# A change to a kernel

A Trainium2 kernel in Tile. Each change is traced through the code before it is run; then its result is given, and at the end why.

## The inputs

From the reference program:

~~~python
D_MODEL = 1024
BATCH = 1
SEQ = 512
DEPTH = 1
DEC_BATCH = 8
DEC_SEQ = 4
PAST_LEN = 4096
PAGE_SIZE = 128
N_META = 16
N_HEADS = 8
QK_NOPE_DIM = 64
QK_ROPE_DIM = 32
V_HEAD_DIM = 64
Q_RANK = 256
KV_RANK = 256
CONV_CH = 512
CONV_WIDTH = 31
D_FF = 2816
ROPE_THETA = 10000.0
EPS = 1e-6
Q_BLOCK = 128
ATTN_WIDTH = N_HEADS * V_HEAD_DIM
MIX_WIDTH = ATTN_WIDTH + CONV_CH
Q_HEAD_DIM = QK_NOPE_DIM + QK_ROPE_DIM
IN_COLS = Q_RANK + KV_RANK + QK_ROPE_DIM + 2 * CONV_CH
SOFTMAX_SCALE = Q_HEAD_DIM ** -0.5
kernel_name = "hybrid_mla_conformer_conv_step"
_first_inputs = setup_inputs
_narrow_inputs = setup_inputs
~~~

The reference program's inputs, by name, type and shape:

~~~text
x_prompt: float32 [1, 512, 1024]
x_sample: float32 [8, 4, 1024]
cache_kv_latent: float32 [1, 320, 128, 256]
cache_k_rope: float32 [1, 320, 128, 32]
state_conv: float32 [1, 8, 30, 512]
page_table: int32 [8, 32]
meta_tokens: float32 [16, 1024]
ffn1_norm: float32 [1, 1024]
ffn1_w_gate: float32 [1, 1024, 2816]
ffn1_w_up: float32 [1, 1024, 2816]
ffn1_w_down: float32 [1, 2816, 1024]
mix_norm: float32 [1, 1024]
w_in: float32 [1, 1024, 1568]
q_norm: float32 [1, 256]
w_uq: float32 [1, 256, 768]
kv_norm: float32 [1, 256]
w_uk: float32 [1, 256, 8, 64]
w_uv: float32 [1, 256, 8, 64]
conv_w: float32 [1, 31, 512]
conv_b: float32 [1, 512]
conv_ln_g: float32 [1, 512]
conv_ln_b: float32 [1, 512]
attn_grp_norm: float32 [1, 512]
conv_grp_norm: float32 [1, 512]
w_out: float32 [1, 1024, 1024]
ffn2_norm: float32 [1, 1024]
ffn2_w_gate: float32 [1, 1024, 2816]
ffn2_w_up: float32 [1, 1024, 2816]
ffn2_w_down: float32 [1, 2816, 1024]
final_norm: float32 [1024]
~~~

## The kernel

This version passes the check below. Parts that the changes do not touch are left out, as marked.

~~~python
from contextlib import ExitStack
import concourse.bass as bass
import concourse.tile as tile
from concourse import mybir
from concourse._compat import with_exitstack
F32 = mybir.dt.float32
F32R = mybir.dt.float32r
I32 = mybir.dt.int32
AF = mybir.ActivationFunctionType
ALU = mybir.AluOpType
AX = mybir.AxisListType
D = 1024
KD = 8
FF = 2816
NF = 22
GROUPS = (8, 7, 7)
NP = 528
NS = 32
T = NP + NS
H2 = T // 2
HP2 = NP // 2
META = 16
NQ = T - META
HQ = NQ // 2
S0 = NQ - NS
H = 8
QT = 128
CW = 31
EPS = 1e-6
SCALE = 96.0 ** -0.5
NPOOL = 320
NEG = -1.0e30
PAD = CW - 1 - META
SEG = PAD + NP
GL = SEG + 8 * (CW - 1 + 4)
NORM0 = 12.5
NORM_LAT = 2.2
RS_LAT = 4.05
LAT_LAT = 1.5
SC_LAT = 4.41
PT_LAT = 0.82
US_LAT = 4.96
UP_LAT = 0.5
CS_LAT = 1.73
CN_LAT = 8.16
AN_LAT = 3.71
TAP_PACE = 0.75
PAGE_TIME = 6.62
AHEAD = 3
NEW_AT = 9
WORKERS = 2
PAGE_LAT = 2.04
WEIGHT_TIME = 0.0
LAST_W = 30
STEPS = "q0k1plr23ue4567"
PLAN = [c for c in STEPS if c not in "pe"]
QS_LAT = 1.23
QN_LAT = 2.12
QL_LAT = 0.96
QB_LAT = 1.7
QSPLIT = 10
BANKS = dict(mm=4, sa=2, nr=2)
BANK_OF = dict(mm="mm", nr="nr", sa="sa", pr="mm")
ENDS = [0, 0, 0, 1, 0, 0, 0, 0, 1, 1, 1, 1, 1, 1, 1, 1]
C_ID = 0
C_MASK = C_ID + 128
C_SMASK = C_MASK + 128
C_END = C_SMASK + 64
P_F1 = 0
P_MIX = 8
P_Q = 16
P_KV = 18
P_AG = 20
P_CG = 24
P_F2 = 28
P_FIN = 36
P_CB = 44
P_LG = 48
P_LB = 52
P_CWT = 56
P_END = P_CWT + 4 * CW
def v2(ap):
    return ap.rearrange("p (a b) -> p a b", a=2)
@with_exitstack
def kernel_body(
# ... lines 86 to 92 left out
    f1_d: bass.AP,
    f2_gu: bass.AP,
    f2_d: bass.AP,
    w_in_t: bass.AP,
    w_r_t: bass.AP,
# ... lines 98 to 113 left out
):
    nc = tc.nc
    PS = bass.MemoryType.PSUM
    const = ctx.enter_context(tc.tile_pool(name="const", bufs=1))
    arena = ctx.enter_context(tc.tile_pool(name="arena", bufs=8))
    tmp = ctx.enter_context(tc.tile_pool(name="tmp", bufs=8))
    wpool = ctx.enter_context(tc.tile_pool(name="wpool", bufs=3))
    small = ctx.enter_context(tc.tile_pool(name="small", bufs=2))
    dram = ctx.enter_context(tc.tile_pool(name="dram", bufs=1, space=bass.MemoryType.DRAM))
    ps_s = ctx.enter_context(tc.tile_pool(name="ps_s", bufs=1, space=PS))
    slots = {"hq": 4, "x": 8, "y": 8, "z": 5, "w": 4, "g": 4}
    def U(tag, shape, dt=F32, name="u"):
        return arena.tile(shape, dt, tag=tag, bufs=slots[tag], name=name)
    def Tm(shape=None, name="t"):
        return tmp.tile(shape or [128, T], F32, tag="t", bufs=10, name=name)
    def MM(name="mm", who="mm"):
        return [SS([128, 512], name, who) for _ in range(2)]
    turn = [t for t in BANKS for _ in range(BANKS[t])]
    def MF():
        out = []
        for _ in range(2):
            turn.append(turn.pop(0))
            out.append(ps_s.tile([128, 512], F32, tag=turn[-1], bufs=BANKS[turn[-1]], name="mm"))
        return out
    def halves(fn, dst, ps, *srcs, r=slice(0, 128), n=HQ):
        for a in range(2):
            c = slice(a * n, a * n + n)
            last = fn(dst[:, c], ps[a][r, 0:n], *(x[:, c] for x in srcs))
        return last.ins
    def SS(shape, name="ss", who="mm"):
        return ps_s.tile(shape, F32, tag=BANK_OF[who], bufs=BANKS[BANK_OF[who]], name=name)
    def v_mul(o, i, x):
        return nc.vector.tensor_tensor(out=o, in0=i, in1=x, op=ALU.mult)
    def s_copy(o, i):
        return nc.scalar.activation(out=o, in_=i, func=AF.Copy)
    def S1(name, n=1, who=""):
        return small.tile([128, n], F32, tag=f"s{n}{who if n == 1 else ''}", bufs={1: {"": 2, "a": 12}.get(who, 8), NS: 2, 256: 4}[n], name=name)
    cst = const.tile([128, C_END], F32, name="cst")
    par = const.tile([128, P_END], F32, name="par")
    ones_c = const.tile([128, 128], F32, name="ones_c")
    unit = const.tile([128, 128], F32R, name="unit")
    lowm = const.tile([128, 1], F32, name="lowm")
    hlb = const.tile([128, 4], F32, name="hlb")
    epsb = const.tile([128, 1], F32, name="epsb")
    pg_sb = const.tile([8, 32], I32, name="pg_sb")
    pr_sb = const.tile([128, 64], I32, name="pr_sb")
    ln_sb = const.tile([128, 1], I32, name="ln_sb")
    ident = cst[:, C_ID:C_ID + 128]
    def col(c):
        return par[:, c:c + 1]
    stream = []
    def add_w(ap, n):
        stream.append((ap, n))
    def add_ffn(gu, dn, apart=0):
        f0 = 0
        for nf in GROUPS:
            for f in range(f0, f0 + nf):
                add_w(gu[f], 2048)
            for d in range(KD - (apart if f0 + nf == NF else 0)):
                add_w(dn[d, :, 128 * f0:128 * (f0 + nf)], 128 * nf)
            f0 += nf
    add_ffn(f1_gu, f1_d)
    for c in PLAN:
        for ap, n in {"q": [(w_in_t[0], 1024), (w_in_t[1], 1024)],
                      "k": [(w_in_t[2], 1024)], "l": [(w_in_t[3], 1024)], "r": [(w_r_t, 512)],
                      "u": [(w_uq_t[0], 1024), (w_uq_t[1], 1024)]}.get(c) or [(w_in_t[4 + int(c, 16)], 1024)]:
            add_w(ap, n)
    add_w(w_uk_t, 1024)
    add_w(w_uv_t, 1024)
    for d, e in [(d, 1) for d in range(KD)] + [(d, 0) for d in range(KD)]:
        add_w(w_out_t[d, :, 512 * e:512 * e + 512], 512)
    add_ffn(f2_gu, f2_d, 2)
    subs = []
    for i, (ap, n) in enumerate(stream):
        for c0 in range(0, n, 512):
            subs.append((i, c0, min(512, n - c0)))
    first_sub = {}
    for j, (i, c0, n) in enumerate(subs):
        first_sub.setdefault(i, j)
    raws, splits = {}, {}
    st = {"dma": 0, "split": 0, "use": 0}
    def w_dma(upto):
        while st["dma"] < min(upto, len(subs)):
            i, c0, n = subs[st["dma"]]
            t = wpool.tile([128, n], F32, tag="wr", bufs=3, name="wr")
            nc.sync.dma_start(out=t, in_=stream[i][0][:, c0:c0 + n])
            raws[st["dma"]] = t
            dma_free[0] = max(dma_free[0], clock[0]) + n * WEIGHT_TIME
            st["dma"] += 1
    def w_split(upto):
        while st["split"] < min(upto, len(subs)):
            j = st["split"]
            n = subs[j][2]
            w_dma(j + 1)
            raw = raws.pop(j)
            hi = wpool.tile([128, n], F32R, tag="wh", bufs=3, name="wh")
            lo = wpool.tile([128, n], F32R, tag="wl", bufs=3, name="wl")
            nc.scalar.activation(out=hi, in_=raw, func=AF.Copy)
            nc.gpsimd.tensor_tensor(out=lo, in0=raw, in1=hi.bitcast(F32), op=ALU.subtract)
            splits[j] = (hi, lo)
            st["split"] += 1
            w_dma(j + 4)
    class Weights:
        def __init__(self):
            self.i = st["use"]
            self.j = first_sub[self.i]
            st["use"] += 1
        def at(self, c, n=128):
            j = self.j + c // 512
            c %= 512
            w_split(j + 1)
            hi, lo = splits[j]
            return hi[:, c:c + n], lo[:, c:c + n]
        def done(self, c):
            j = self.j + c // 512
            splits.pop(j)
            w_split(j + 4)
    def mm3(ps, wh, wl, xh, xl, n, first, last, m=128):
        for o, pairs in ((0, ((wh, xh), (wh, xl))), (1, ((wl, xh),))):
            for j, (w, x) in enumerate(pairs):
                for a in range(2):
                    nc.tensor.matmul(
                        out=ps[a][:m, 0:n],
                        lhsT=w,
                        rhs=x[:, a * n:(a + 1) * n],
                        start=first and o == 0 and j == 0,
                        stop=last and o == 1,
                    )
    class Ev:
        def __init__(self):
            self.at = None
            self.val = None
        def set(self, val=None, after=0.0):
            self.at = clock[0] + after
            self.val = val
        @property
        def ready(self):
            return self.at is not None and self.at <= clock[0]
    class Sleep:
        def __init__(self, us):
            self.us = us
    clock = [0.0]
# ... lines 256 to 258 left out
    def spawn(gen, prio):
        serial[0] += 1
        procs.append([prio, serial[0], clock[0], None, gen])
    def run():
        while procs:
            ready = []
            nxt = None
            for p in procs:
                if p[3] is not None:
                    if p[3].at is None:
                        continue
                    t = max(p[3].at, p[2])
                else:
                    t = p[2]
                if t <= clock[0]:
                    ready.append(p)
                elif nxt is None or t < nxt:
                    nxt = t
            if not ready:
                assert nxt is not None, "processes wait for each other"
                clock[0] = nxt
                continue
            p = min(ready, key=lambda q: (q[0], q[1]))
            p[3] = None
            try:
                y = next(p[4])
            except StopIteration:
                procs.remove(p)
                continue
            if isinstance(y, Ev):
                p[3] = y
            elif isinstance(y, Sleep):
                p[2] = clock[0] + y.us
            else:
                clock[0] += y
                p[2] = clock[0]
    last_rsqrt = [None]
    last_silu = [None]
    def rsqrt(ssums, oi, q, t0=0, site=0, scale=1.0, times=1.0):
        p1 = SS([128, q], "p1", "nr")
        for i, ssum in enumerate(ssums):
            for j in range(4):
                nc.tensor.matmul(
                    out=p1[32 * j:32 * j + 32, :], lhsT=ones_c[:, 0:32], rhs=ssum[:, t0 + q * j:t0 + q * j + q],
                    start=(i == 0), stop=(i == len(ssums) - 1), tile_position=(0, 32 * j),
                )
        scale *= (0.5, 2.0, 1.0)[oi]
        r = tmp.tile([128, 3, q], F32, tag="r", bufs=1, name="r")
# ... lines 307 to 312 left out
        rr = tmp.tile([128, q], F32R, tag="rr", bufs=1, name="rr")
        last_rsqrt[0] = nc.vector.scalar_tensor_tensor(out=rr, in0=r1, scalar=lowm[:, 0:1], in1=r0, op0=ALU.mult, op1=ALU.add)
        return rr
    def newton3(p1, r0, r1, rx, scale=1.0, times=1.0):
        x = rx
        i = r1.bitcast(I32)
        nc.vector.tensor_scalar(out=x, in0=p1, scalar1=scale, scalar2=EPS, op0=ALU.mult, op1=ALU.add)
        nc.vector.tensor_scalar(out=i, in0=x.bitcast(I32), scalar1=1, scalar2=None, op0=ALU.logical_shift_right)
        nc.vector.tensor_scalar(out=r0.bitcast(I32), in0=i, scalar1=-1.0, scalar2=1597463007.0, op0=ALU.mult, op1=ALU.add)
        for n in range(3):
            f = times if n == 2 else 1.0
            nc.vector.tensor_tensor(out=r1, in0=x, in1=r0, op=ALU.mult)
            nc.vector.scalar_tensor_tensor(out=r1, in0=r1, scalar=-0.5 * f, in1=r0, op0=ALU.mult, op1=ALU.mult)
            nc.vector.scalar_tensor_tensor(out=r0, in0=r1, scalar=1.5 * f, in1=r0, op0=ALU.add, op1=ALU.mult)
    def newton(p1, r0, r1, scale=1.0):
        nc.scalar.activation(out=r0, in_=p1, func=AF.Sqrt, scale=scale, bias=epsb[:, 0:1])
        nc.vector.reciprocal(out=r0, in_=r0)
        nc.vector.scalar_tensor_tensor(out=r1, in0=p1, scalar=EPS / scale, in1=r0, op0=ALU.add, op1=ALU.mult)
        nc.vector.scalar_tensor_tensor(out=r1, in0=r1, scalar=-0.5 * scale, in1=r0, op0=ALU.mult, op1=ALU.mult)
        nc.vector.scalar_tensor_tensor(out=r0, in0=r1, scalar=1.5, in1=r0, op0=ALU.add, op1=ALU.mult)
    def warm(n):
        ps = SS([128, 128], "warm")
        for _ in range(n):
            nc.tensor.matmul(out=ps, lhsT=ones_c, rhs=ones_c, start=True, stop=True)
    def spread(rb, r0):
        q = r0.shape[-1]
        for j in range(4):
            r = slice(32 * j, 32 * j + 2)
            p2 = SS([128, q], "p2", "nr")
            nc.tensor.matmul(out=p2, lhsT=unit[r], rhs=r0[r], start=True, stop=True, tile_position=(32 * j, 0))
            if j % 2 == 0:
                nc.scalar.activation(out=rb[:, q * j:q * j + q], in_=p2, func=AF.Copy)
            else:
                nc.vector.tensor_copy(out=rb[:, q * j:q * j + q], in_=p2)
    def rsqrt_proc(get_ssum, oi, ev, n=NQ, site=0, scale=1.0, times=1.0):
        q = n // 4
        r0 = rsqrt(get_ssum(), oi, q, 0, site, scale, times)
        yield 0.3
        yield Sleep(RS_LAT)
        rb = tmp.tile([128, n], F32, tag="rb", bufs=2, name="rb")
        spread(rb, r0)
        yield 0.95
        ev.set(rb)
    def rsqrt_after(us, get_ssum, oi, n, site):
        ev = Ev()
        def norm():
            yield Sleep(us)
            yield from rsqrt_proc(get_ssum, oi, ev, n, site)
        spawn(norm(), 0)
        return ev
    def square(part, after=None, pool=False):
        sq = Tm([128, part.shape[-1]], "sq")
        if pool:
            ins = nc.gpsimd.tensor_tensor(out=sq, in0=part, in1=part, op=ALU.mult)
        else:
            ins = nc.scalar.activation(out=sq, in_=part, func=AF.Square)
        if after is not None:
            tc.add_manual_dep(ins.ins, after.ins.name, mybir.DependencyInfo(
                mybir.DependencyClass.NoSync, mybir.DependencyReason.DATA), reason="the products wait for less")
        return sq
    def accumulate(s, part, after=None, pool=False):
        sq = square(part, after, pool)
        if s is not None:
            nc.vector.tensor_tensor(out=sq, in0=s, in1=sq, op=ALU.add)
        return sq
    hs = [None] * 4
    def hk(k):
        return hs[k // 2][:, k % 2]
    class Split:
        def __init__(self, gain, n):
            self.g = gain
            self.n = n
            self.x = [None] * KD
            self.ssum = None
            self.ev = None
        def feed(self, k, square=True):
            xk = U("x", [128, 2, self.n], F32R, "xs")
            fed = nc.scalar.activation(out=xk[:, 0], in_=hk(k), func=AF.Copy, scale=col(self.g + k))
            nc.vector.scalar_tensor_tensor(
                out=xk[:, 1], in0=hk(k), scalar=col(self.g + k), in1=xk[:, 0].bitcast(F32), op0=ALU.mult, op1=ALU.subtract
            )
            self.x[k] = xk
            if square:
                self.square(k)
            return fed
        def square(self, k, after=None, pool=False):
            self.ssum = accumulate(self.ssum, hk(k), after, pool)
            if k == KD - 1 and self.g != P_FIN:
                self.ev = rsqrt_after(NORM0 if self.g == P_F1 else NORM_LAT, lambda: [self.ssum], 0, self.n, {P_F1: 0, P_MIX: 1, P_F2: 7}[self.g])
    class Evict:
        def __init__(self, ev, most=2):
            self.ev = ev
            self.most = most
            self.q = []
        def add(self, fn):
            self.q.append(fn)
            self.flush()
        def flush(self):
            if self.ev.ready:
                for fn in self.q:
                    fn()
                self.q = []
        def room(self):
            self.flush()
            if len(self.q) >= self.most:
                yield self.ev
                self.flush()
        def drain(self):
            if self.q:
                yield self.ev
                self.flush()
    anchors = []
    def late(inst):
        tc.add_manual_dep(inst.ins, (anchors.pop(0) if len(anchors) > 1 else anchors[0]).name, mybir.DependencyInfo(
            mybir.DependencyClass.Sync, mybir.DependencyReason.DATA), reason="not before the mixers come near")
        return inst
    def ffn(xs, hook, tail=None):
        ev = Evict(xs.ev, 1)
        n = xs.n // 2
        for gi, nf in enumerate(GROUPS):
            hid = []
            for f in range(nf):
                gu = []
                w = Weights()
                pair = [MF()]
                for kh in range(2):
                    for j in range(2):
                        if len(pair) == j:
                            yield from ev.room()
                            pair.append(MF())
                        for k in range(4 * kh, 4 * kh + 4):
                            mm3(pair[j], *w.at(1024 * kh + 512 * j + 128 * (k % 4)), xs.x[k][:, 0], xs.x[k][:, 1], n,
                                k == 0, k == KD - 1)
                            yield 0.715
                            ev.flush()
                        w.done(1024 * kh + 512 * j)
                def evict(pair=pair, gu=gu):
                    for j in range(2):
                        t = Tm([128, 2 * n], "gu")
                        halves(v_mul, t, pair[j], xs.ev.val, n=n)
                        if j == 0:
                            last_silu[0] = nc.scalar.activation(out=t, in_=t, func=AF.Silu)
                        gu.append(t)
                    x = U("y", [128, 2, 2 * n], F32R, "hid")
                    hv = Tm([128, 2 * n], "hv")
                    nc.vector.tensor_tensor(out=hv, in0=gu[0], in1=gu[1], op=ALU.mult)
                    nc.scalar.activation(out=x[:, 0], in_=hv, func=AF.Copy)
                    nc.gpsimd.tensor_tensor(out=x[:, 1], in0=hv, in1=x[:, 0].bitcast(F32), op=ALU.subtract)
                    hid.append(x)
                ev.add(evict)
            yield from ev.drain()
            if gi == len(GROUPS) - 1:
                xs.x = None
                table = nc.scalar.activation(out=S1("first"), in_=epsb, func=AF.Sqrt)
                tc.add_manual_dep(table.ins, last_silu[0].ins.name, mybir.DependencyInfo(
                    mybir.DependencyClass.NoSync, mybir.DependencyReason.DATA), reason="not before the last table is done with")
            for d in range(KD):
                if tail is not None and gi == len(GROUPS) - 1:
                    if d == 0:
                        ends = tail.load(128 * nf)
                    elif d == KD - 2:
                        yield from tail.run(ends, hid)
                        break
                ps = MF()
                w = Weights()
                for i in range(nf):
                    mm3(ps, *w.at(128 * i), hid[i][:, 0], hid[i][:, 1], n, i == 0, i == nf - 1)
                    if i % 4 == 3 or i == nf - 1:
                        w.done(128 * i)
                    yield 0.715
                last = halves(lambda o, i, x: nc.vector.scalar_tensor_tensor(
                    out=o, in0=i, scalar=0.5, in1=x, op0=ALU.mult, op1=ALU.add), hk(d), ps, hk(d), n=n)
                if gi > 0 and xs.n == T:
                    anchors.append(last)
                if gi == len(GROUPS) - 1:
                    hook(d)
    def proj(src, m=128, t0=0):
        w = Weights()
        ps = MM()
        for k in range(KD):
            mm3(ps, *w.at(m * k, m), src.x[k][:, 0, t0:T], src.x[k][:, 1, t0:T], (T - t0) // 2, k == 0, k == KD - 1, m)
            if (m * k + m) % 512 == 0:
                w.done(m * k)
            if k < KD - 1:
                yield 0.715
        return ps
    def latent_tile(src, ev, c, j, t0=0):
        yield from ev.room()
        ps = yield from proj(src, 128, t0)
        ev.add(lambda: halves(v_mul, c[:, j], ps, src.ev.val[:, t0:T], n=(T - t0) // 2))
        yield 0.715
    def latent_finish(c, gain, done):
        s = [square(c[:, j]) for j in range(2)]
        yield Sleep(LAT_LAT)
        ev = Ev()
        n = c.shape[-1]
        yield from rsqrt_proc(lambda: s, 1, ev, n, 2 if gain == P_Q else 3)
        s = None
        hi = U("z", [128, 2, n], F32R, "lh")
        lo = U("z", [128, 2, n], F32R, "ll")
        for j in range(2):
            nc.vector.scalar_tensor_tensor(
                out=c[:, j], in0=c[:, j], scalar=col(gain + j), in1=ev.val, op0=ALU.mult, op1=ALU.mult
            )
            nc.scalar.activation(out=hi[:, j], in_=c[:, j], func=AF.Copy)
            nc.vector.tensor_tensor(out=lo[:, j], in0=c[:, j], in1=hi[:, j].bitcast(F32), op=ALU.subtract)
        done.set((hi, lo), 4.0)
    glu = [None] * 4
    conv_in = [Ev() for _ in range(4)]
# ... lines 522 to 525 left out
    def acc(ct):
        return acc2[ct // 2][:, ct % 2]
    zs = []
    def conv_half(src, ev, j):
        yield from ev.room()
        ps = yield from proj(src)
        def evict():
            z = Tm(name="z")
            if j == 1:
                halves(v_mul, z, ps, src.ev.val, n=H2)
                nc.scalar.activation(out=z, in_=z, func=AF.Tanh, scale=0.5)
            else:
                halves(lambda o, i, x: nc.vector.scalar_tensor_tensor(out=o, in0=i, scalar=0.5, in1=x, op0=ALU.mult, op1=ALU.mult),
                       z, ps, src.ev.val, n=H2)
            zs.append(z)
        ev.add(evict)
        yield 0.715
    def conv_gate(ev, ct):
        yield from ev.drain()
        g = U("g", [128, GL], F32, "glu")
        seg = g[:, SEG:GL].rearrange("p (b s) -> p b s", b=8)
        nc.gpsimd.memset(g[:, 0:PAD], 0.0)
        late(nc.sync.dma_start(out=seg[:, :, 0:CW - 1], in_=state_t[:, ct]))
        nc.vector.scalar_tensor_tensor(
            out=g[:, PAD:SEG], in0=zs[1][:, 0:NP], scalar=1.0, in1=zs[0][:, 0:NP], op0=ALU.add, op1=ALU.mult
# ... lines 551 to 560 left out
    def scaled(a, gain, r, out=None):
        out = a if out is None else out
        nc.vector.scalar_tensor_tensor(out=out, in0=a, scalar=col(gain), in1=r, op0=ALU.mult, op1=ALU.mult)
        return out
    def split(a, eng, tag):
        o = U(tag, [128, 2, NQ], F32R, "mix")
        nc.scalar.activation(out=o[:, 0], in_=a, func=AF.Copy)
        eng.tensor_tensor(out=o[:, 1], in0=a, in1=o[:, 0].bitcast(F32), op=ALU.subtract)
        return o[:, 0], o[:, 1]
    def conv_proc():
        last_tap = None
        for ct in range(4):
# ... lines 573 to 589 left out
            for tp in range(CW):
                w = col(P_CWT + ct * CW + tp)
                if tp == 0:
                    first_tap = nc.vector.tensor_scalar(out=a[:, 0:S0], in0=g[:, 0:S0], scalar1=w, scalar2=col(P_CB + ct),
                                                        op0=ALU.mult, op1=ALU.add)
                    if last_tap is not None:
                        tc.add_manual_dep(first_tap.ins, last_tap.ins.name, mybir.DependencyInfo(
# ... lines 597 to 604 left out
    def conv_sum(ct):
        if ct == 1:
            csum[0] = U("g", [128, NQ], F32, "cs")
            nc.gpsimd.tensor_tensor(out=csum[0], in0=acc(0), in1=acc(1), op=ALU.add)
        elif ct > 1:
            nc.gpsimd.tensor_tensor(out=csum[0], in0=csum[0], in1=acc(ct), op=ALU.add)
# ... lines 611 to 623 left out
        ev = Ev()
# ... lines 625 to 637 left out
        ev = Ev()
# ... lines 639 to 648 left out
    qlat = const.tile([128, 2, 2, 128], F32, name="qlat")
    qbd = const.tile([128, 2, 128], F32, name="qbd")
    kr = const.tile([64, T], F32, name="kr")
# ... lines 652 to 654 left out
    ccs = const.tile([128, 2, NS], F32, name="ccs")
    ot = [None, None]
    o_acc = [const.tile([128, 256], F32, name=f"o_acc{g}") for g in range(2)]
# ... lines 658 to 660 left out
    NCHUNK = 16
    last_page = [None]
    def load_chunk(i, after=None):
# ... lines 664 to 666 left out
        rope = small.tile([128, 2, 128], F32, tag="rope", bufs=AHEAD + 1, name="rope")
        tiles = [U("w" if i % 3 == 0 and i <= LAST_W else "y", [128, 2, 512], F32, "page") for _ in range(4)]
        for pg in range(2):
# ... lines 670 to 681 left out
            for b in range(4):
                last_page[0] = nc.sync.dma_start(out=tiles[b][:, pg], in_=pool_c[bass.ds(vals[b], 1)].rearrange("o p c -> p (o c)")).ins
                if after is not None and pg == 0:
                    tc.add_manual_dep(last_page[0], after.name, mybir.DependencyInfo(mybir.DependencyClass.Sync, mybir.DependencyReason.DATA), reason="slots")
        dma_free[0] = max(dma_free[0], clock[0]) + PAGE_TIME
        chunks[i] = (rope, tiles, dma_free[0] + PAGE_LAT)
    def soft_update(g, s_ap, n, first):
        nm = S1("nm", 1, "a")
        p = S1("p", 256)
# ... lines 691 to 707 left out
        rope, tiles, _ = chunks[i]
        ps = SS([128, 2, 128], "sc", "sa")
# ... lines 710 to 718 left out
    def chunk_pt(p):
        pt = SS([128, 2, 128], "pt", "sa")
        for pg in range(2):
            nc.tensor.transpose(out=pt[:, pg], in_=p[:, 128 * pg:128 * pg + 128], identity=ident)
        pts = S1("pts", 256)
        nc.scalar.activation(out=pts, in_=pt.rearrange("p a b -> p (a b)"), func=AF.Copy)
        return pts
    def chunk_pv(i, pts, al):
        g = i // NCHUNK
        _, tiles, _ = chunks.pop(i)
# ... lines 729 to 738 left out
    def add_o(g, ob, al):
        if al is None:
            nc.vector.tensor_copy(out=o_acc[g], in_=ob)
        else:
            nc.vector.scalar_tensor_tensor(out=o_acc[g], in0=o_acc[g], scalar=al[:, 0:1], in1=ob, op0=ALU.mult, op1=ALU.add)
    def sample_new(g, first):
        ps = SS([128, NS], "sn", "sa")
        for kk in range(2):
# ... lines 747 to 763 left out
    def sample_end(g, done):
        rl = S1("rl", 1, "a")
        nc.vector.reciprocal(out=rl, in_=l_run[g])
        nc.vector.tensor_scalar(out=o_acc[g], in0=o_acc[g], scalar1=rl[:, 0:1], scalar2=None, op0=ALU.mult)
        yield Sleep(1.2)
        ps = SS([128, 2, 128], "ot", "sa")
        for kk in range(2):
            nc.tensor.transpose(out=ps[:, kk], in_=o_acc[g][:, 128 * kk:128 * kk + 128], identity=ident)
        ot[g] = Tm([128, 2, 128], "ot")
        nc.scalar.activation(out=ot[g], in_=ps, func=AF.Copy)
        yield 0.45
        done.set(None, 0.8)
# ... lines 776 to 836 left out
    at = [None, None]
    kp, vt = [None] * 4, [None] * 3
    def keys(j):
        return (0, META) if j == 0 else (META + QT * (j - 1), QT)
    def v_of(j, hd):
        r = slice(32 * (hd % 2), 32 * (hd % 2) + META) if j == 0 else slice(0, QT)
        c = 64 * (hd // 2) if j == 0 else 64 * hd
        return vt[j // 2][r, j % 2, c:c + 64]
# ... lines 845 to 881 left out
    def unit_scores(i, qp, p, t):
        nk = META + QT * (t + 1)
        out = []
        rl = small.tile([QT, 2, 64], F32, tag=f"dgl{i}", bufs=2, name="rl")
# ... lines 886 to 917 left out
        ps = SS([128, 2, QT], "pt0", "pr")
# ... lines 919 to 938 left out
    def unit_pv(p, t, ptss, rl):
        if at[p // 2] is None:
            at[p // 2] = U("z", [128, 2, NQ], F32, "at")
        ps = SS([128, QT], "po", "pr")
        for j in range(t + 2):
            for o in range(2):
                nc.tensor.matmul(out=ps[64 * o:64 * o + 64], lhsT=v_of(j, 2 * p + o),
                                 rhs=ptss[0][32 * o:32 * o + META] if j == 0 else ptss[1][o][:, j - 1],
                                 start=(j == 0), stop=(j == t + 1), tile_position=(32 * o if j == 0 else 0, 64 * o))
        nc.vector.tensor_tensor(out=at[p // 2][:, p % 2, QT * t:QT * t + QT], in0=ps, in1=rl, op=ALU.mult)
    def prompt_worker(i, qp, units, done):
        while units:
            p, t = units.pop(0)
# ... lines 952 to 962 left out
    hscr = dram.tile([128, KD, NQ], F32, name="hscr")
    def main():
        xs = Split(P_F1, T)
# ... lines 966 to 992 left out
        ev = Evict(mix.ev)
        cosT, sinT = U("g", [128, T], F32, "cosT"), U("g", [128, T], F32, "sinT")
        late(nc.sync.dma_start(out=cosT, in_=rope_t[:, 0]))
        late(nc.sync.dma_start(out=sinT, in_=rope_t[:, 1]))
# ... lines 997 to 1005 left out
        def queries():
            qc = lat["q"] = U("z", [128, 2, NQ], F32, "qc")
            for j in range(2):
                yield from latent_tile(mix, ev, qc, j, META)
            yield from ev.drain()
            spawn(sample_latent(qc[:, :, S0:NQ]), 0)
            for i in range(1, AHEAD):
                load_chunk(i)
# ... lines 1014 to 1066 left out
        def latents(j):
            if j == 0:
                lat["c"] = U("z", [128, 2, T], F32, "cc")
            yield from latent_tile(mix, ev, lat["c"], j)
        def prompt_latent():
            yield from ev.drain()
            spawn(latent_finish(lat.pop("q")[:, :, 0:S0], P_Q, q_ev), 0)
        def rotary():
            yield from ev.room()
            ps = yield from proj(mix, 64)
            yield 0.715
            ta, tb, t0 = Tm(name="ta"), Tm(name="tb"), Tm(name="t0")
            halves(v_mul, t0[0:64], ps, mix.ev.val[0:64], r=slice(0, 64), n=H2)
            nc.vector.tensor_tensor(out=ta[32:64], in0=t0[0:32], in1=sinT[0:32], op=ALU.mult)
            nc.vector.tensor_tensor(out=tb[32:64], in0=t0[32:64], in1=cosT[32:64], op=ALU.mult)
            nc.vector.tensor_tensor(out=kr[32:64], in0=ta[32:64], in1=tb[32:64], op=ALU.add)
            nc.vector.tensor_copy(out=krs, in_=kr[32:64, NP:T])
            nc.sync.dma_start(out=kr_t, in_=kr[32:64])
        qp = []
        def prompt_queries():
# ... lines 1087 to 1093 left out
            n = S0 // 2
            def uq(w, c0):
                ps = MM()
                for k in range(2):
                    mm3(ps, *w.at(512 * k + c0), qh[:, k], ql[:, k], n, k == 0, k == 1)
                return ps
# ... lines 1100 to 1108 left out
            for j in range(2):
# ... lines 1110 to 1116 left out
                for i in range(4):
                    hd = 4 * j + i
                    r0 = slice(32 * i, 32 * i + 32)
                    dst = qp[hd // 2][64:96, 0] if hd % 2 == 0 else qp[hd // 2][32:64, 1]
                    nc.gpsimd.tensor_tensor(out=dst, in0=t1[r0], in1=t2[r0], op=ALU.add)
                yield 1.35
            w.done(0)
            w.done(512)
        def latents_end():
            yield from ev.drain()
            spawn(latent_finish(lat["c"], P_KV, c_ev), 0)
            spawn(latents_out(), 0)
        def latents_out():
            yield c_ev
            cc = lat.pop("c")
            for j in range(2):
                nc.sync.dma_start(out=kv_t[:, j], in_=cc[:, j])
            ps = SS([32, 256], "cn")
            for kk in range(2):
                nc.tensor.transpose(out=ps[:, 128 * kk:128 * kk + 128], in_=cc[:, kk, NP:T], identity=ident)
            nc.vector.tensor_copy(out=cn, in_=ps)
            nc.vector.tensor_copy(out=ccs, in_=cc[:, :, NP:T])
            yield 0.45
            new_ev.set()
        spawn(conv_proc(), 0)
        steps = {"q": queries,  "p": prompt_latent, "k": lambda: latents(0), "l": lambda: latents(1), "r": rotary,
                 "u": prompt_queries, "e": latents_end}
        for c in STEPS:
            if c in steps:
                yield from steps[c]()
            else:
                yield from conv_half(mix, ev, int(c, 16) % 2)
                if int(c, 16) % 2:
                    yield from conv_gate(ev, int(c, 16) // 2)
        mix.x = None
        if not c_ev.ready:
            yield c_ev
        yield from prompt_kv(*c_ev.val)
        c_ev.val = None
        units = [(p, t) for p in range(4) for t in range(4)]
        p_done = [Ev() for _ in range(WORKERS)]
        for i in range(WORKERS):
            spawn(prompt_worker(i, qp, units, p_done[i]), 2)
        a_ev = Ev()
        mix_a = []
        def attn_norm():
            for e in p_done + [s_done]:
                yield e
            s = [square(at[j // 2][:, j % 2]) for j in range(4)]
            yield Sleep(AN_LAT)
            ev = Ev()
            yield from rsqrt_proc(lambda: s, 2, ev, site=6)
            s = None
            for j in range(4):
                mix_a.append(split(scaled(at[j // 2][:, j % 2], P_AG + j, ev.val), nc.vector, "y"))
            at[0] = at[1] = None
            a_ev.set(None, 2.0)
        spawn(attn_norm(), 0)
        def out_half(parts):
            ps = MM()
            w = Weights()
            for i in range(4):
                mm3(ps, *w.at(128 * i), *parts[i], HQ, i == 0, i == 3)
                if i == 3:
                    w.done(0)
                yield 0.715
            halves(lambda o, i, x: nc.vector.tensor_tensor(out=o, in0=i, in1=x, op=ALU.add), hk(d), ps, hk(d))
        yield conv_done
        yield w_free
        for j in range(4):
            hs[j] = U("w", [128, 2, NQ], F32, "h")
            nc.sync.dma_start(out=hs[j], in_=hscr[:, 2 * j:2 * j + 2, :])
        for d in range(KD):
            yield from out_half(conv_out)
        yield a_ev
        f2 = Split(P_F2, NQ)
        for d in range(KD):
            yield from out_half(mix_a)
            f2.feed(d)
        for i in range(4):
            conv_out[i] = None
        mix_a.clear()
        fin = Split(P_FIN, NQ)
        class Tail:
            def load(self, n):
                raw = [U("x", [128, n], F32, "er") for _ in range(2)]
                out = []
                for i in range(2):
                    nc.sync.dma_start(out=raw[i], in_=f2_d[KD - 2 + i, :, 128 * NF - n:])
                for i in range(2):
                    hi, lo = U("x", [128, n], F32R, "eh"), U("x", [128, n], F32R, "el")
                    nc.scalar.activation(out=hi, in_=raw[i], func=AF.Copy)
                    nc.gpsimd.tensor_tensor(out=lo, in0=raw[i], in1=hi.bitcast(F32), op=ALU.subtract)
                    out.append((hi, lo))
                return out
            def run(self, ends, hid):
                hg = Tm([128, 2, HQ], "hg"), U("x", [128, 3, HQ], F32, "hg")
                for a in range(2):
                    for k in range(2):
                        nc.scalar.activation(out=hg[a][:, k], in_=hk(k)[:, a * HQ:a * HQ + HQ], func=AF.Copy, scale=col(P_FIN + k))
                ps = [[SS([128, HQ], "mm") for _ in range(2)] for _ in range(2)]
                steps = [self.norm(a, ps[a], hg[a]) for a in range(2)]
                nf = len(hid)
                for a in range(2):
                    for i in range(2):
                        wh, wl = ends[i]
                        for f in range(nf):
                            w = slice(128 * f, 128 * f + 128)
                            for j, (w_, x) in enumerate(((wh, 0), (wh, 1), (wl, 0))):
                                nc.tensor.matmul(out=ps[a][i], lhsT=w_[:, w], rhs=hid[f][:, x, a * HQ:(a + 1) * HQ],
                                                 start=(f == 0 and j == 0), stop=(f == nf - 1 and j == 2))
                            if a == 1 and (i, f) in ((0, 4), (1, 3)):
                                next(steps[0])
                            yield 0.36
                        h = hk(KD - 2 + i)[:, a * HQ:a * HQ + HQ]
                        nc.vector.scalar_tensor_tensor(out=h, in0=ps[a][i], scalar=0.5, in1=h, op0=ALU.mult, op1=ALU.add)
                        sq = Tm([128, HQ], "sq")
                        nc.scalar.activation(out=sq, in_=h, func=AF.Square)
                        self.sq = getattr(self, "sq", []) + [sq]
                        if a == 1 and i == 0:
                            nc.scalar.activation(out=hg[1][:, 2], in_=h, func=AF.Copy, scale=col(P_FIN + KD - 2))
                for a in ENDS:
                    next(steps[a], None)
            def norm(self, a, ps, hg):
                c = slice(a * HQ, a * HQ + HQ)
                r0 = rsqrt([fin.ssum[:, c]] + self.sq[2 * a:2 * a + 2], 0, HQ // 4)
                yield
                rb = Tm([128, HQ], "rb")
                spread(rb, r0)
                y = Tm([128, 2, HQ], "y")
                nc.gpsimd.tensor_tensor(out=y, in0=hg[:, 0:2], in1=rb.unsqueeze(1).to_broadcast([128, 2, HQ]), op=ALU.mult)
                nc.scalar.dma_start(out=y_t[:, 0:2, c], in_=y)
                yield
                for k in range(2, KD):
                    if k % 2 == 0:
                        y = Tm([128, 2, HQ], "y")
                    if k == 6 and a == 1:
                        nc.gpsimd.tensor_tensor(out=y[:, 0], in0=hg[:, 2], in1=rb, op=ALU.mult)
                        yield
                        continue
                    ins = nc.vector.scalar_tensor_tensor(out=y[:, k % 2], in0=hk(k)[:, c], scalar=col(P_FIN + k), in1=rb,
                                                         op0=ALU.mult, op1=ALU.mult)
                    if a == 0 and k >= 4:
                        tc.add_manual_dep(ins.ins, last_rsqrt[0].ins.name, mybir.DependencyInfo(
                            mybir.DependencyClass.NoSync, mybir.DependencyReason.DATA), reason="the last norm comes first")
                    if k % 2 == 1:
                        nc.sync.dma_start(out=y_t[:, k - 1:k + 1, c], in_=y)
                    yield
        yield from ffn(f2, fin.square, Tail())
    nc.vector.memset(ones_c, 1.0 / 512)
    warm(12)
    nc.vector.memset(epsb, EPS)
    first = S1("first")
    nc.scalar.activation(out=first, in_=epsb, func=AF.Sqrt)
    nc.sync.dma_start(out=par, in_=params)
    nc.vector.tensor_scalar(out=unit, in0=ones_c, scalar1=512.0, scalar2=None, op0=ALU.mult)
    nc.vector.memset(lowm, -1.0)
    for j in range(4):
        nc.vector.memset(lowm[32 * j:32 * j + 1], 0.0)
    nc.vector.tensor_scalar(out=hlb, in0=par[:, P_LB:P_LB + 4], scalar1=0.5, scalar2=None, op0=ALU.mult)
    spawn(main(), 5)
    run()
_OUT_SHAPES = [(128, KD, NQ), (128, 2, T), (32, T), (128, 4, CW - 1), (128, 4, 8, CW - 1)]
def _constants():
    import numpy as np
    c = np.zeros((128, C_END), np.float32)
    c[:, C_ID:C_ID + 128] = np.eye(128, dtype=np.float32)
    half = 16
    inv = np.float32(10000.0) ** (-np.arange(half, dtype=np.float32) / np.float32(half))
    pos = np.concatenate([np.arange(NP), np.tile(4096 + np.arange(4), 8)]).astype(np.float32)
    ang = (pos[None, :] * inv[:, None]).astype(np.float32)
    cos, sin = np.cos(ang), np.sin(ang)
    rot = np.stack([np.tile(np.concatenate([cos, cos]), (4, 1)), np.tile(np.concatenate([-sin, sin]), (4, 1))], axis=1)
# ... lines 1290 to 1297 left out
def _layout(inputs):
    import numpy as np
    a = {k: np.asarray(v) for k, v in inputs.items()}
    def rows(w, n):
        return w.reshape(n, 128, -1).transpose(1, 0, 2)
    def vec(v):
        return v.reshape(-1, 128).T
# ... lines 1305 to 1312 left out
    for n in ("1", "2"):
        gu = np.stack([a[f"ffn{n}_w_gate"][0], a[f"ffn{n}_w_up"][0]])
        gu = gu.reshape(2, KD, 128, NF, 128).transpose(3, 0, 2, 1, 4)
        gu = gu.reshape(NF, 2, 128, 2, 512).transpose(0, 2, 3, 1, 4)
        out[f"f{n}_gu"] = gu.reshape(NF, 128, 2048)
        dn = a[f"ffn{n}_w_down"][0].reshape(NF, 128, KD, 128).transpose(2, 1, 0, 3)
        out[f"f{n}_d"] = dn.reshape(KD, 128, NF * 128)
    w_in = a["w_in"][0]
    swap = np.r_[16:32, 0:16]
# ... lines 1322 to 1324 left out
    out["w_in_t"] = np.stack([rows(w, KD).reshape(128, KD * 128) for w in order])
    wr = w_in[:, 512:544]
    out["w_r_t"] = rows(np.concatenate([wr[:, swap], wr], axis=1), KD).reshape(128, KD * 64)
    uq = a["w_uq"][0].reshape(256, H, 96)
    nope = uq[:, :, 0:64].reshape(256, 512)
# ... lines 1330 to 1348 left out
_INS = ["x_t", "consts", "rope_t", "params", "f1_gu", "f1_d", "f2_gu", "f2_d", "w_in_t", "w_r_t", "w_uq_t", "w_uk_t", "w_ukT",
        "w_uv_t", "w_out_t", "pool_c", "pool_r", "state_t", "pages", "pages_rep", "lane"]
def kernel(**inputs):
# ... lines 1352 to 1357 left out
    for name in _INS:
        arrays[f"in_{name}"] = laid[name]
        args.append(nc.dram_tensor(f"in_{name}", laid[name].shape, mybir.dt.from_np(laid[name].dtype), kind="ExternalInput").ap())
    for i, shape in enumerate(_OUT_SHAPES):
        args.append(nc.dram_tensor(f"out_{i}", shape, F32, kind="ExternalOutput").ap())
# ... lines 1363 to 1376 left out
~~~

## The check

Each version is built for the chip and then run in the instruction-level simulator with its race detector on. The run must end, and the outputs must be finite and agree with the reference within bounds. A version can fail by a data race, a semaphore race, a deadlock, NaN or inf, wrong values, a read of memory that it has not written, or a refusal by the build. The simulator fills memory that was never written with NaN and refuses most reads of bytes that still belong to an earlier tile. Tile gives a tile its slot at its first write; tiles of one tag take their slots in the order in which the code first writes them, while other ready work may be reordered; a deadlock over slots is found when the kernel is built. The race detector takes semaphore waits and drains, with what follows from them, as order. Queue order serves between TensorE's matmuls and transposes, except in the row-tile case below; on another engine it does not order a compute instruction's write after an earlier compute instruction's read, whatever the distance. It also counts as data races, when nothing orders them, two engines on one PSUM bank and 32-partition quadrant, reads included; two matmuls from different row tiles of one tiling mode into one bank and quadrant; and two Pool instructions in which different Q7 cores both read or both write the same 16 partitions, the cores being counted from each operand's start partition. A wait on an engine's compute instruction covers its earlier compute instructions. Most reads of SBUF or PSUM bytes last written under another tensor's name are refused, padding included.

## Change 1, to the kernel above

~~~diff
--- before.py
+++ after.py
@@ -14,6 +14,7 @@
 FF = 2816
 NF = 22
 GROUPS = (8, 7, 7)
+PLAIN = 3
 NP = 528
 NS = 32
 T = NP + NS
@@ -164,11 +165,11 @@
     stream = []
     def add_w(ap, n):
         stream.append((ap, n))
-    def add_ffn(gu, dn, apart=0):
+    def add_ffn(gu, dn, apart=0, plain=NF):
         f0 = 0
         for nf in GROUPS:
             for f in range(f0, f0 + nf):
-                add_w(gu[f], 2048)
+                add_w(gu[f], 2048 if f < plain else 0)
             for d in range(KD - (apart if f0 + nf == NF else 0)):
                 add_w(dn[d, :, 128 * f0:128 * (f0 + nf)], 128 * nf)
             f0 += nf
@@ -182,11 +183,14 @@
     add_w(w_uv_t, 1024)
     for d, e in [(d, 1) for d in range(KD)] + [(d, 0) for d in range(KD)]:
         add_w(w_out_t[d, :, 512 * e:512 * e + 512], 512)
-    add_ffn(f2_gu, f2_d, 2)
+    add_ffn(f2_gu, f2_d, 2, PLAIN)
     subs = []
     for i, (ap, n) in enumerate(stream):
         for c0 in range(0, n, 512):
             subs.append((i, c0, min(512, n - c0)))
+        if n == 0:
+            for m in range(7):
+                subs.append((i, m, 0))
     first_sub = {}
     for j, (i, c0, n) in enumerate(subs):
         first_sub.setdefault(i, j)
@@ -195,6 +199,15 @@
     def w_dma(upto):
         while st["dma"] < min(upto, len(subs)):
             i, c0, n = subs[st["dma"]]
+            if n == 0:
+                if c0 == 0:
+                    raws[i, "a"] = []
+                    for kh in range(2):
+                        t = U("x", [128, 2, 512], F32, "ra")
+                        nc.sync.dma_start(out=t, in_=stream[i][0][:, 1024 * kh:1024 * kh + 1024])
+                        raws[i, "a"].append(t)
+                st["dma"] += 1
+                continue
             t = wpool.tile([128, n], F32, tag="wr", bufs=3, name="wr")
             nc.sync.dma_start(out=t, in_=stream[i][0][:, c0:c0 + n])
             raws[st["dma"]] = t
@@ -205,6 +218,11 @@
             j = st["split"]
             n = subs[j][2]
             w_dma(j + 1)
+            if n == 0:
+                splits[j] = seven(*subs[j][0:2])
+                st["split"] += 1
+                w_dma(j + 8)
+                continue
             raw = raws.pop(j)
             hi = wpool.tile([128, n], F32R, tag="wh", bufs=3, name="wh")
             lo = wpool.tile([128, n], F32R, tag="wl", bufs=3, name="wl")
@@ -213,6 +231,37 @@
             splits[j] = (hi, lo)
             st["split"] += 1
             w_dma(j + 4)
+    def seven(i, m):
+        a = raws[i, "a"]
+        (a11, a21), (a12, a22) = ((t[:, j] for j in range(2)) for t in a)
+        s = raws.setdefault((i, "s"), {})
+        def total(name, x, y, op):
+            s[name] = wpool.tile([128, 512], F32, tag="wr", bufs=3, name="ws")
+            nc.vector.tensor_tensor(out=s[name], in0=x, in1=y, op=op)
+            return s[name]
+        if m == 0:
+            w = a11
+        elif m == 1:
+            w = total(1, a21, a22, ALU.add)
+        elif m == 2:
+            w = total(2, s.pop(1), a11, ALU.subtract)
+        elif m == 3:
+            w = total(4, a12, s.pop(2), ALU.subtract)
+        elif m == 4:
+            s.clear()
+            w = total(3, a11, a21, ALU.subtract)
+        elif m == 5:
+            s.clear()
+            w = a12
+        else:
+            w = a22
+            raws.pop((i, "a"))
+            raws.pop((i, "s"))
+        hi = wpool.tile([128, 512], F32R, tag="wh", bufs=3, name="wh")
+        lo = wpool.tile([128, 512], F32R, tag="wl", bufs=3, name="wl")
+        nc.scalar.activation(out=hi, in_=w, func=AF.Copy)
+        nc.vector.tensor_tensor(out=lo, in0=w, in1=hi.bitcast(F32), op=ALU.subtract)
+        return hi, lo
     class Weights:
         def __init__(self):
             self.i = st["use"]
@@ -224,6 +273,12 @@
             w_split(j + 1)
             hi, lo = splits[j]
             return hi[:, c:c + n], lo[:, c:c + n]
+        def product(self, m):
+            w_split(self.j + m + 1)
+            return splits[self.j + m]
+        def spent(self, m):
+            splits.pop(self.j + m)
+            w_split(self.j + m + 4)
         def done(self, c):
             j = self.j + c // 512
             splits.pop(j)
@@ -426,12 +481,106 @@
         tc.add_manual_dep(inst.ins, (anchors.pop(0) if len(anchors) > 1 else anchors[0]).name, mybir.DependencyInfo(
             mybir.DependencyClass.Sync, mybir.DependencyReason.DATA), reason="not before the mixers come near")
         return inst
-    def ffn(xs, hook, tail=None):
+    class Combos:
+        def __init__(self, xs):
+            self.xs = xs
+            self.n = xs.n // 2
+            self.at = {}
+        def split(self, k, names, src, tag):
+            t = U(tag, [128, 2, src.shape[-1]], F32R, "xc")
+            nc.scalar.activation(out=t[:, 0], in_=src, func=AF.Copy)
+            nc.vector.tensor_tensor(out=t[:, 1], in0=src, in1=t[:, 0].bitcast(F32), op=ALU.subtract)
+            for i, name in enumerate(names):
+                c = slice(i * self.n, i * self.n + self.n)
+                self.at[name, k] = t[:, 0, c], t[:, 1, c]
+        def steps(self):
+            n = self.n
+            late = []
+            for k in range(4):
+                x, sums = {}, {}
+                def norm(i, k=k, x=x):
+                    x[i] = Tm([128, 2 * n], "xn")
+                    nc.vector.scalar_tensor_tensor(out=x[i], in0=hk(k + 4 * i), scalar=col(self.xs.g + k + 4 * i),
+                                                   in1=self.xs.ev.val, op0=ALU.mult, op1=ALU.mult)
+                def add(i, j, a, b, op=ALU.subtract, x=x, sums=sums):
+                    if i not in sums:
+                        sums[i] = Tm([128, 2, n], "xt")
+                    nc.vector.tensor_tensor(out=sums[i][:, j], in0=a(), in1=b(), op=op)
+                def b(i, j, x=x):
+                    return lambda: x[i][:, j * n:j * n + n]
+                def t(i, j, sums=sums):
+                    return lambda: sums[i][:, j]
+                yield lambda: norm(0)
+                yield lambda: self.split(k, ["b11"], x[0][:, 0:n], "g")
+                yield lambda: norm(1)
+                yield lambda: (add(0, 0, b(0, 1), b(0, 0)), add(0, 1, b(1, 1), t(0, 0)))
+                yield lambda: self.split(k, ["t1", "t2"], sums[0].rearrange("p a b -> p (a b)"), "z" if k < 2 else "hq")
+                yield lambda: (add(1, 0, b(1, 1), b(0, 1)), add(1, 1, b(1, 0), t(0, 1)))
+                yield lambda: self.split(k, ["b21", "b22"], x[1], "z" if k < 2 else "hq")
+                yield lambda: (self.split(k, ["t3", "t4"], sums[1].rearrange("p a b -> p (a b)"), "x"), x.clear(), sums.clear())
+    def seven_unit(w, cb, n, hid):
+        def bank():
+            turn.append(turn.pop(0))
+            return ps_s.tile([128, n], F32, tag=turn[-1], bufs=BANKS[turn[-1]], name="mm")
+        def mm(m, ps, name, first):
+            wh, wl = w.product(m)
+            for k in range(4):
+                xh, xl = cb.at[name, k]
+                c = slice(128 * k, 128 * k + 128)
+                for j, (w_, x) in enumerate(((wh, xh), (wh, xl), (wl, xh))):
+                    nc.tensor.matmul(out=ps, lhsT=w_[:, c], rhs=x, start=first and k == 0 and j == 0, stop=k == 3 and j == 2,
+                                     skip_group_check=True)
+                yield 0.376
+            w.spent(m)
+        def snap(src):
+            s = Tm([128, n], "sn")
+            nc.scalar.activation(out=s, in_=src, func=AF.Copy)
+            return s
+        def add(out, a, b):
+            nc.vector.tensor_tensor(out=out, in0=a, in1=b, op=ALU.add)
+        b1, b2, b3 = bank(), bank(), bank()
+        g = Tm([128, 2 * n], "gu")
+        yield from mm(0, b1, "b11", True)
+        s1 = snap(b1)
+        yield from mm(1, b2, "t1", True)
+        s5 = snap(b2)
+        yield from mm(2, b1, "t2", False)
+        u2 = snap(b1)
+        yield from mm(3, b2, "b22", False)
+        add(g[:, n:], b2, u2)
+        u2 = None
+        yield from mm(4, b1, "t3", False)
+        add(b2, b1, s5)
+        s5 = None
+        yield from mm(5, b3, "b21", True)
+        add(g[:, 0:n], b3, s1)
+        s1 = b3 = None
+        last_silu[0] = nc.scalar.activation(out=g, in_=g, func=AF.Silu)
+        yield from mm(6, b1, "t4", False)
+        hv = Tm([128, 2 * n], "hv")
+        for a, ps in ((0, b1), (1, b2)):
+            c = slice(a * n, a * n + n)
+            nc.vector.tensor_tensor(out=hv[:, c], in0=g[:, c], in1=ps, op=ALU.mult)
+        x = U("y", [128, 2, 2 * n], F32R, "hid")
+        nc.scalar.activation(out=x[:, 0], in_=hv, func=AF.Copy)
+        nc.vector.tensor_tensor(out=x[:, 1], in0=hv, in1=x[:, 0].bitcast(F32), op=ALU.subtract)
+        hid.append(x)
+    def ffn(xs, hook, tail=None, plain=NF):
         ev = Evict(xs.ev, 1)
         n = xs.n // 2
+        cb = steps = None
+        f_all = 0
         for gi, nf in enumerate(GROUPS):
             hid = []
             for f in range(nf):
+                f_all += 1
+                if f_all > plain:
+                    yield from ev.drain()
+                    while steps is not None and (step := next(steps, None)) is not None:
+                        step()
+                    steps = xs.x = None
+                    yield from seven_unit(Weights(), cb, n, hid)
+                    continue
                 gu = []
                 w = Weights()
                 pair = [MF()]
@@ -445,7 +594,16 @@
                                 k == 0, k == KD - 1)
                             yield 0.715
                             ev.flush()
+                            if plain < NF and xs.ev.ready:
+                                if cb is None:
+                                    cb = Combos(xs)
+                                    steps = cb.steps()
+                                if (step := next(steps, None)) is not None:
+                                    step()
                         w.done(1024 * kh + 512 * j)
+                    if f_all == plain:
+                        for k in range(4 * kh, 4 * kh + 4):
+                            xs.x[k] = None
                 def evict(pair=pair, gu=gu):
                     for j in range(2):
                         t = Tm([128, 2 * n], "gu")
@@ -462,7 +620,7 @@
                 ev.add(evict)
             yield from ev.drain()
             if gi == len(GROUPS) - 1:
-                xs.x = None
+                xs.x = cb = None
                 table = nc.scalar.activation(out=S1("first"), in_=epsb, func=AF.Sqrt)
                 tc.add_manual_dep(table.ins, last_silu[0].ins.name, mybir.DependencyInfo(
                     mybir.DependencyClass.NoSync, mybir.DependencyReason.DATA), reason="not before the last table is done with")
@@ -1262,7 +1420,7 @@
                     if k % 2 == 1:
                         nc.sync.dma_start(out=y_t[:, k - 1:k + 1, c], in_=y)
                     yield
-        yield from ffn(f2, fin.square, Tail())
+        yield from ffn(f2, fin.square, Tail(), PLAIN)
     nc.vector.memset(ones_c, 1.0 / 512)
     warm(12)
     nc.vector.memset(epsb, EPS)
~~~

### Trace

1. The hunks, in the diff's order.
   - `PLAIN = 3`: how many second-FFN column tiles keep the old path.
   - `add_ffn(..., plain)`: from f = 3 on, `f2_gu[f]` enters the stream with n = 0.
   - `subs`: an n = 0 entry becomes seven records `(i, m, 0)`.
   - `w_dma`: record m = 0 loads two `[128, 2, 512]` tiles of arena tag "x" on the sync queue; the others only count.
   - `w_split`: such a record calls `seven`, then `w_dma(j + 8)`.
   - `seven`: sums in tag "wr" (3 slots), splits in "wh" and "wl" (3 each).
   - `product`, `spent`: index the seven records.
   - `Combos`: splits in "g", "z", "hq" and "x", temporaries in tmp tag "t".
   - `seven_unit`: three PSUM banks, "t" tiles, one "y".
   - `ffn`: the new branch, the steps, clearing of `xs.x`.
   - The last call passes `PLAIN`.

2. Do the blocks match the host layout? `gu.reshape(NF, 2, 128, 2, 512).transpose(0, 2, 3, 1, 4)` gives column order kh, j, 512. The tile of kh = 0 holds gate (a11) and up (a21) over the first four k; kh = 1 holds a12 and a22. The unpacking in `seven` agrees.

3. Is the arithmetic right? S1 = a21+a22, S2 = S1-a11, S4 = a12-S2, S3 = a11-a21. T1 = b12-b11, T2 = b22-T1, T3 = b22-b12, T4 = b21-T2.
   - b1 runs through a11·b11, then + S2·T2 (copied as `u2`), + S3·T3, + a22·T4, which is the up half 1.
   - b2 is S1·T1, then + S4·b22; adding `u2` gives the gate half 2.
   - `add(b2, b1, s5)` gives the up half 2, read before product 6 changes b1.
   - b3 + s1 is the gate half 1.

   All four outputs are right, with `norm` applying gain and rsqrt beforehand.

4. Do the later matmuls accumulate? b1 opens with `start=True` and continues with False. The Trainium skill's PSUM page says a first matmul clears the written bits of its bank and quadrants, and that later ones add where the bits are set. Each of b1, b2, b3 is a separate bank-sized tile of 272·4 = 1088 bytes, so no other group clears them. VectorE's write into b2 is fp32 and no matmul follows on it. In `add(b2, b1, s5)` only b1 is a PSUM input, which is legal.

5. Is `hk` read after the down products change it? The branch `f_all > plain` exhausts `steps` at f = 3, before group 0's down loop. The reads precede the updates in the code, and the dependency tracking orders them.

6. Do the arena slots hold? The new tiles are 2·544·4 = 4352 bytes in "z", "hq" and "x", 4096 for `ra`, and 2176 in "g" against GL = 814 columns, 3256 bytes. "x" and "z" already hold `[128, 2, 560]`, 4480 bytes. The first "hq" shape is in left-out lines and cannot be judged here. In "x", eight `xs` tiles are followed by four t3/t4 tiles, then `ra` pairs. The `xs` tiles end with the matmuls of f = 2, whose weights (records 8 to 11) are loaded before record 12's `ra`. Those matmuls need no t3/t4 tile, so no cycle shows in "x".

7. Does "t" block while t3/t4 waits? Up to four `sums[1]` tiles wait for "x", and `f2.ssum` may be kept as well. That leaves five of ten, and an eviction takes three. The eviction's operands do not depend on t3/t4; no cycle shows there.

8. The tag "wr" now serves two kinds of tile: `name="wr"` loads and `name="ws"` sums, with `bufs=3`. In a unit in the middle of a group, with first record J, `w_dma(j + 8)` at j = J reaches record J+7, which is the next unit's m = 0. That loads "x" tiles only, so "wr" carries just sums. At most S1 and S2, or S2 and S4, overlap there, and two slots suffice.

9. What changes at the last unit of group 0, f = 7? Records J to J+6 are its seven products; J+7 onward are the down weights, `128 * nf` = 1024 columns, two 512-column records each. Call them D0, D1 and so on. The preceding unit's last split, j = J-1, called `w_dma(J + 7)`, so records through J+6 are passed and D0 is not yet loaded.
   - j = J: `seven(i, 0)` uses a11 and needs no "wr". Then `w_dma(J + 8)` loads D0: first "wr" tile.
   - j = J+1: `total(1, a21, a22, ALU.add)` writes S1: second. Then `w_dma(J + 9)` loads D1: third.
   - j = J+2: `w = total(2, s.pop(1), a11, ALU.subtract)` writes S2: a fourth tile, which reads S1.

10. Which of the three slots can be freed for S2?
   - S1 is read by S2's own instruction, so its release waits for S2 to be written.
   - D0 is released after its split at j = J+7. That split writes a "wh" tile, and the tag's first writes follow code order: the "wh" tiles of m = 2 to m = 6 come before D0's. The one of m = 2 copies S2.
   - D1's split comes later still.

   `s.pop(1)` only drops a Python name; the subtraction still accesses S1.

11. Could reordering help? S2 cannot take a slot ahead of D1, because tiles of one tag are first written in code order: D0, S1, D1, S2. Other ready work may move, but D0's split is not ready, lacking its turn in "wh". Older "wr" tiles, such as the previous unit's S3, are released after their splits and do not count. The cycle is S2 → a "wr" slot → D0's split → m = 2's "wh" → S2, with S1 held by S2 itself.

12. Does any line limit the lookahead there? `w_dma` stops only at `min(upto, len(subs))`, and `n` at D0 is 512, so the new branch is skipped and a "wr" tile is allocated. Nothing tests for outstanding "wr" tiles. The ends of groups 1 and 2 have the same shape.

13. Weighing: the products, PSUM flags and layouts come out right. The slot cycle in "wr" at f = 7 of the second FFN follows from printed lines and holds on every schedule. It should be met when the kernel is built, before any value is computed. The forecast is a deadlock over slots.

Verdict before the run: it deadlocks (chance of passing: 4 in 100).

### Result

The version deadlocked.

~~~text
DeadlockException: Deadlock detected!
Tile ws_11471 (needed by I-11472, InstTensorTensor from kernel.py::240) is waiting for a slot of tag 'wr' of pool 'wpool' (bufs=3); all of that tag's slots are held by wr_11434, wr_11455, ws_11449.
Tile ra_12378 (needed by I-12379, InstDMACopy from kernel.py::207) is waiting for a slot of tag 'x' of pool 'arena' (bufs=8); all of that tag's slots are held by ra_11292, ra_11979, ra_12071, ra_12236, xc_10580, xc_10664, xc_10760, xc_10844.
If the tiles on a line above must be live at the same time, raise bufs= for their tag or give some of them another tag.
  line 1521, in kernel: with tile.TileContext(nc, schedule_with_timeline_sim=True) as tc:
~~~

## Trying a fix

Steps 9 to 11 found it: ws_11471 is S2, and its 'wr' slots hold wr_11434 (D0), wr_11455 (D1) and ws_11449 (S1). The wait of ra_12378 for 'x' likely follows from that stall. The fault is the new `w_dma(j + 8)`; down weights must follow S3.

~~~diff
--- before.py
+++ after.py
@@ -222,5 +222,5 @@
                 splits[j] = seven(*subs[j][0:2])
                 st["split"] += 1
-                w_dma(j + 8)
+                w_dma(j + 4)
                 continue
             raw = raws.pop(j)
~~~

At m = 3 the lookahead ends at record J+6; D0 loads at m = 4, after S3 is allocated. The 'wr' order becomes S1, S2, S4, S3, D0, and two slots serve the sums at all three group ends. 'x' holds four xc and at most four ra, exactly eight. No space is added. The remaining risk is a later fault in the units or tail that the build had not reached. Chance of passing: 72 in 100.

The patched version gave wrong values.

~~~text
output 0 (1, 512, 1024): relative error 9.536e-01 (under 2e-2 is asked for); farthest at (0, 18, 522): -6.310348987579346 for 7.19473934173584
output 1 (8, 4, 1024): relative error 9.598e-01 (under 2e-2 is asked for); farthest at (2, 0, 1022): 6.542516708374023 for -6.208090782165527
output 2 (1, 1, 528, 256): relative error 9.816e-07 (under 2e-2 is asked for); farthest at (0, 0, 114, 110): -7.15830135345459 for -7.158316135406494
output 3 (1, 1, 528, 32): relative error 9.698e-07 (under 2e-2 is asked for); farthest at (0, 0, 512, 17): -0.8339934945106506 for -0.8339893817901611
output 4 (1, 1, 30, 512): relative error 1.059e-06 (under 2e-2 is asked for); farthest at (0, 0, 23, 34): 1.9247881174087524 for 1.9247914552688599
output 5 (1, 8, 4, 256): relative error 9.725e-07 (under 2e-2 is asked for); farthest at (0, 2, 3, 250): 3.9579689502716064 for 3.9579567909240723
[cut]
~~~

### A second try, on top of the first

The first try cured the 'wr' deadlock, and the build now completes; wrong values, which the deadlock hid, show in outputs 0 and 1, while printed outputs 2 to 5 agree near 1e-6. The fault is in the second FFN's new weights. In `seven`, `((t[:, j] for j in range(2)) for t in a)` nests lazy generators. Unpacking takes both inner generators from the outer one before either runs, so both read its final `t`, the kh = 1 tile. Thus a11 becomes a12 and a21 becomes a22, which makes steps 2 and 3 fail. It also explains the first message: 'x' listed one ra per unit, since the kh = 0 tile was never read. The repair must bind each tile at once; an inner list does so. No other printed unpacking nests generators this way.

~~~diff
--- before.py
+++ after.py
@@ -234,5 +234,5 @@
     def seven(i, m):
         a = raws[i, "a"]
-        (a11, a21), (a12, a22) = ((t[:, j] for j in range(2)) for t in a)
+        (a11, a21), (a12, a22) = [[t[:, j] for j in range(2)] for t in a]
         s = raws.setdefault((i, "s"), {})
         def total(name, x, y, op):
~~~

With eager lists a11 and a21 come from the kh = 0 tile, and the seven products expand to the required four sums. The kh = 0 tiles now stay live until S3. With the shorter lookahead two units hold four ra slots beside four xc, exactly the eight of 'x', and each earlier pair can be freed first. The remaining risk is slot pressure or a race in this tighter order. Chance of passing: 87 in 100.

The patched version passed the check.

The run confirms that both patches together pass; it was not run on a chip. The patch cures the fault. Run 2 tested the shorter lookahead without the list. "down weights must follow S3" is too strong: loading D0 after S4 and D1 after S3 would leave S3 a slot too, as would a separate tag for the sums if space were found for it. Given up: the next unit's `ra` loads start at m = 4 instead of m = 0.

## Why change 1 failed

The rule of the stall is the given one that tiles of one tag are first written in code order. Before the change "wr" held raw loads only. Each was freed by its own split, and the splits came in the order of the loads, so no tile in the tag waited for a later one.

The wrong values rest on a rule of Python: the element expression of an inner generator looks up the outer loop's variable when the generator runs, not when it is made; only its first iterable, here `range(2)`, is evaluated when it is made.

On a chip. The build stops while the instructions are being ordered, so no program exists and nothing reaches a chip.

The trace in hindsight. Steps 9 to 11 decided the first run; their order D0, S1, D1, S2 matches the holders' ids.

Step 2 is false where it says "The unpacking in `seven` agrees". Step 3, "All four outputs are right", and step 13, "layouts come out right", fall with it. The second run showed this fault as wrong values, and the patched version passes with the list.

Step 6 left the "hq" shape open as unprinted. Its order in "x", "four t3/t4 tiles, then `ra` pairs", is also false. Record 12's pair is loaded by the `w.done` after the 28th `mm3` of f = 0 to 2. The last t3/t4 tile is step 32 of steps that run at most one per `mm3`, so that tile comes after the pair in code order. That step's conclusion does not need the order.

To carry over. When new temporaries join a tag that a prefetch also fills, count slots where the prefetch crosses into the next kind of weight. Evaluate nested generator expressions by hand.
